# A change to a kernel

A Trainium2 kernel in raw Bass. Each change is traced through the code before it is run; then its result is given, and at the end why.

## The inputs

From the reference program:

~~~python
D_MODEL = 2048
BATCH = 1
SEQ = 256
DEPTH = 2
HEAD_DIM = 64
EPS = 1e-6
NEG = -1e30
A_WIDTH = D_MODEL // 2
A_BLOCKS = 16
A_BLOCK = A_WIDTH // A_BLOCKS
CONV_WIDTH = 4
RG_C = 8.0
B_HEADS = (D_MODEL // 2) // HEAD_DIM
B_WIDTH = B_HEADS * HEAD_DIM
DILATION_PAIRS = ((128, 1), (512, 4), (2048, 16))
EVEN_IN = 2 * A_WIDTH + 3 * B_WIDTH
EVEN_MIX = A_WIDTH + B_WIDTH
C_HEADS = D_MODEL // (2 * HEAD_DIM)
C_QK = HEAD_DIM
C_V = 2 * HEAD_DIM
ODD_IN = C_HEADS * (4 * C_QK + C_V)
ODD_MIX = C_HEADS * C_V
Q_BLOCK = 128
ROPE_THETA = 500000.0
ROT_DIM = HEAD_DIM // 4
D_FF = -(-8 * D_MODEL // (3 * 256)) * 256
N_EVEN = (DEPTH + 1) // 2
N_ODD = DEPTH // 2
kernel_name = "hybrid_rglru_dilated_diffattn_encoder"
~~~

The reference program's inputs, by name, type and shape:

~~~text
x: float32 [1, 256, 2048]
norm_mix_pre: float32 [2, 2048]
norm_mix_post: float32 [2, 2048]
norm_ffn_pre: float32 [2, 2048]
norm_ffn_post: float32 [2, 2048]
ev_w_in: float32 [1, 2048, 5120]
ev_conv_w: float32 [1, 4, 1024]
ev_conv_b: float32 [1, 1024]
ev_w_r: float32 [1, 2, 16, 64, 64]
ev_b_r: float32 [1, 2, 1024]
ev_w_i: float32 [1, 2, 16, 64, 64]
ev_b_i: float32 [1, 2, 1024]
ev_lam: float32 [1, 2, 1024]
ev_w_out: float32 [1, 2048, 2048]
od_w_in: float32 [1, 2048, 6144]
od_lam_q1: float32 [1, 64]
od_lam_k1: float32 [1, 64]
od_lam_q2: float32 [1, 64]
od_lam_k2: float32 [1, 64]
od_subln: float32 [1, 128]
od_w_out: float32 [1, 2048, 2048]
ffn_w_gate: float32 [2, 2048, 5632]
ffn_w_up: float32 [2, 2048, 5632]
ffn_w_down: float32 [2, 5632, 2048]
~~~

## The kernel

This version passes the check below. Parts that the changes do not touch are left out, as marked.

~~~python
import math
from contextlib import ExitStack
import numpy as np
import concourse.bass as bass
from concourse import mybir
F32 = mybir.dt.float32
F32R = mybir.dt.float32r
BF16 = mybir.dt.bfloat16
ALU = mybir.AluOpType
ACT = mybir.ActivationFunctionType
AX = mybir.AxisListType
P = 128
T = 256
NT = T // P
D = 2048
KC = 512
# ... lines 17 to 19 left out
NEG = -1e30
HD = 64
SCALE = HD ** -0.5
ROT = HD // 4
# ... lines 24 to 28 left out
CV = 2 * HD
# ... lines 30 to 40 left out
RG_X = 6
KEYS_SLOT = ((20, 31), (6, 12))
XP = T + CONV - 1
# ... lines 44 to 48 left out
    def __init__(self, kind, b=0, layer=None, slot=None, passes=(0, 3), src=None, what=None, g=0, t=0, c=0, i=0,
                 n=0, u=0, s=0, head=0, head_free=0, v_group=0, evac=None):
        self.kind, self.b, self.layer = kind, b, layer
# ... lines 52 to 61 left out
        self.u, self.n, self.first, self.last, self.layer = u, n, first, last, layer
# ... lines 63 to 67 left out
ENTRIES = ("P1B", "P1A", "d0", "P5A", "d1", "P5B", "P6A", "P6B", "P3B",
# ... lines 69 to 95 left out
        self.layer, self.j, self.index, self.first = layer, j, index, j == 0
# ... lines 97 to 103 left out
        h = 2 * len(DOWNS) * self.index + 2 * DOWNS.index(f"d{j}") + t
        return h % BANKS, h // BANKS
def drains(index, k):
    return (2 * len(DOWNS) * (index + 1) + BANKS - 1 - k) // BANKS
def loads_of(body):
    return FIRST_LOADS[len(EARLY):] if body.first else LOADS
class Part:
    def __init__(self, layer=0, tasks=None, bodies=None, tail=None):
        self.layer, self.tasks, self.bodies, self.tail = layer, tasks, bodies, tail
class Tail:
    def __init__(self, e, m):
        self.e, self.m = e, m
def ahead(u, lead):
    return u + 1 + min(lead, 1 + max(u, 0) // 2)
class Plan:
    def __init__(self):
        self.u = self.n = self.e = self.m = self.heads = self.ropes = 0
        self.stats = self.squares = self.updates = self.xm = 0
        self.y_gains, self.y_counts = {"pool": 0, "dve": 0}, {}
        self.source = {}
        self.ready, self.read, self.pt, self.parts = {}, {}, {}, []
        self.stat, self.update, self.squared, self.y_gained = {}, {}, {}, {}
        self.bodies = 0
        self.place, self.after, self.heads_of, self.head_units, self.x_read, self.wholes, self.last_body = {}, {}, [], [], [], {}, []
        self.last_ups = []
    def slot(self, w, kg, n, first, last, **where):
        self.u += 1
        return Slot(self.u - 1, kg, n, first, last, w, **where)
def mixer_slots(plan, layer):
    slots, evacs, b = [], {}, 2 * layer
    def unit(w, kg, cb, region, first, last):
        slots.append(plan.slot(w, kg, plan.n, first, last, cb=cb, region=region, layer=layer))
        plan.n += last
    if layer == 0:
        order = ([("xr", g, 2 + g) for g in range(2)] + [("gate", g, g) for g in range(2)]
                 + [(w, g, 4 + 2 * i + g) for g in range(2) for i, w in enumerate("qkv")])
        groups, w_in, w_out = 2, "ev_in", "ev_out"
    else:
        columns = {"q": 0, "k": 4, "v": 8}
        order = [(w, g, columns[w] + g) for g in range(4) for w in ("qkv" if g else "qvk")]
        groups, w_in, w_out = 4, "od_in", "od_out"
    def put(slot, front=False, **what):
        task = Task(layer=layer, b=b, **what)
        slots[slot].post.insert(0, task) if front else slots[slot].post.append(task)
        return task
    for kg in range(NC):
# ... lines 150 to 152 left out
    for i, (what, g, cb) in enumerate(order):
# ... lines 154 to 156 left out
            for kg in range(NC):
                unit(w_in, kg, cb, "h", kg == 0, kg == NC - 1)
            s = len(slots) - 1
        head_free = plan.heads + HEADS_OF_GROUP * (g - 1) if g >= 2 else 0
        evacs[what, g] = put(s, kind="evac", what=what, g=g, n=slots[s].n, u=slots[s].u, s=s, head_free=head_free)
        if what in ("q", "k"):
            evacs[what, g].rope = plan.ropes
            plan.ropes += NT
    n_in = len(slots)
    for kg in range(NC):
        for cb in range(NC):
            unit(w_out, kg, cb, "y", True, True)
    for (what, g), evac in evacs.items():
        if what != "v":
            for t in range(NT):
                if (what, g) == ("xr", 0):
                    slots[evac.s + 1].mid.append(Task("T", b, layer, src=what, g=g, t=t, evac=evac))
                else:
                    put(evac.s + 1 + (what in ("q", "k")), kind="T", src=what, g=g, t=t, evac=evac)
    starts = [evacs["v", g].s + 1 + 2 * (layer == 0 and g == 0) for g in range(groups)]
    if layer == 1:
        starts[0] = evacs["k", 0].s + 3
    for s in range(len(slots)):
        for kind, lag in (("s0", 0), ("pt", 1), ("pv", 2), ("s", 0)):
            for g, start in enumerate(starts):
                i = s - start - lag
                if 0 <= i < HEADS_OF_GROUP:
                    task = put(s, kind=kind, g=g, i=i, n=plan.heads + HEADS_OF_GROUP * g + i, v_group=evacs["v", g].n)
                    if kind == "pt" and layer == 1:
                        slots[s].early.append(Task("difference", n=task.n))
    for g, start in enumerate(starts):
        kg = g + 2 if layer == 0 else g
        last_head = plan.heads + HEADS_OF_GROUP * (g + 1) - 1
        if layer == 1:
            put(start + HEADS_OF_GROUP + 1, kind="heads", g=g)
            slots[start + HEADS_OF_GROUP + 2].early.append(Task("heads_scale", g=g))
        for t in range(NT):
            s = n_in if kg == 2 else start + HEADS_OF_GROUP + 2
            if layer == 1 and g < groups - 1:
                s += 1
            task = Task("T", b, layer, src="tok", g=kg, t=t, head=last_head)
            slots[s].post.insert(t if kg == 2 else len(slots[s].post), task)
    plan.heads += HEADS_OF_GROUP * groups
    if layer == 0:
        slot_of = [(12, 17, 21, 25)[i // 2] + 2 * (i % 2) for i in range(AT)]
        for i, s in enumerate(slot_of):
            put(RG_FIRST + i, kind="rg_conv", i=i)
# ... lines 204 to 218 left out
        put(s, kind="zero_keys", i=i)
# ... lines 220 to 256 left out
def boundary_tasks(b):
    return (lambda c, t: Task("update", b, c=c, t=t), lambda c, t: Task("T", b, src="x", g=c, t=t),
# ... lines 259 to 270 left out
        return next(i for i, task in enumerate(tasks) if task.kind == kind and task.u == u)
# ... lines 272 to 279 left out
def boundary(b, before, after):
    update, turn, square = boundary_tasks(b)
    add, y_square, rms_y, y_gain = y_tasks(b)
    s0, s1, s2, s3 = before
    a0, a1, a2, a3, a4, a5 = after
    u = s0.u
    tasks = half(s0, 0, [hi(u + 3)]) + half(s0, 1) + half(s1, 0, [lo(u + 2)], [hi(u + 4), add(s0, 1)])
    tasks += half(s1, 1, [], [lo(u + 3)]) + [add(s1, 0), y_square(s1, 0), hi(u + 5), add(s0, 0)] + half(s2, 0)
    tasks += [y_gain(1, 0, "dve"), lo(u + 4), add(s2, 0)] + half(s3, 0, [y_square(s0, 0)], [y_gain(0, 0, "dve")])
    tasks += [y_square(s2, 0), add(s3, 0), y_square(s3, 0), y_gain(2, 0), rms_y(0)] + half(s2, 1, [], [add(s1, 1)])
    tasks += [y_square(s0, 1), update(0, 0), add(s2, 1), hi(u + 6), lo(u + 5)]
# ... lines 291 to 303 left out
def last_boundary(b, before):
    update, turn, square = boundary_tasks(b)
    add, y_square, rms_y, y_gain = y_tasks(b)
    s0, s1, s2, s3 = before
    u = s0.u
    tasks = half(s0, 0) + [hi(u + 3), lo(u + 2)] + half(s1, 0) + [add(s0, 0), y_square(s0, 0), y_gain(0, 0)]
    tasks += half(s2, 0) + [add(s1, 0), y_square(s1, 0), y_gain(1, 0)] + half(s0, 1)
    tasks += [add(s2, 0), y_square(s2, 0), y_gain(2, 0), lo(u + 3), add(s0, 1), y_square(s0, 1), y_gain(0, 1)]
# ... lines 312 to 318 left out
def with_early_loads(tasks, body):
    ready = max(i for i, task in enumerate(tasks)
                if task.kind == "y_gain" and task.what == "pool" or task.kind == "T" and task.g == 1 and task.t == 1)
    early = [Task("early_load", src=body, what=name) for name in EARLY[:2]]
    return tasks[:ready + 1] + early + tasks[ready + 1:]
def number(plan, tasks):
    for task in tasks:
        if task.kind == "T":
            task.e = plan.e
            plan.e += 1
            if task.src != "x":
                plan.read["tok" if task.src == "tok" else "stage", task.t] = task.e
            key = {"x": ("x", task.b), "tok": ("y", task.layer)}.get(task.src, (task.src, task.layer))
            plan.ready[(*key, task.g, task.t)] = task.e
            plan.source[(*key, task.g, task.t)] = task
            if task.src == "tok":
                task.m = plan.m
                plan.m += 1
            if task.src == "x":
                task.m = plan.xm
                task.update = plan.update.get((task.b, task.g, task.t))
                plan.xm += KT
        elif task.kind == "pt":
            task.e = plan.e
            plan.e += 1
            plan.pt[task.n] = task.e
        elif task.kind in ("rms_x", "rms_y"):
            task.stat, task.sq = plan.stats, plan.squares
            plan.stat[task.kind, task.b, task.t] = plan.stats
            plan.stats += 1
        elif task.kind in ("square", "y_square"):
            task.sq, task.update = plan.squares, plan.update.get((task.b, task.c, task.t))
            task.stat = plan.stat.get(("rms_x", task.b - 1, 0))
            plan.squares += 1
            if task.kind == "y_square":
                plan.squared[task.b, task.slot.cb, task.t] = plan.squares
        elif task.kind == "y_gain":
            task.sq, task.gained = plan.squared[task.b, task.c, task.t], plan.y_gains[task.what]
            plan.y_gained[task.b, task.c, task.t] = task.what, plan.y_gains[task.what]
            plan.y_gains[task.what] += 1
            plan.y_counts[task.b] = dict(plan.y_gains)
        if task.kind in ("evac", "silu"):
            task.stat = plan.stat["rms_x", task.b, 0]
        if task.kind == "update":
# ... lines 363 to 367 left out
        if task.kind in ("evac", "update", "pv", "s", "silu", "gate_up"):
            task.tok_free = [plan.read.get(("tok", t)) for t in range(NT)]
            task.stage_free = [plan.read.get(("stage", t)) for t in range(NT)]
        if task.kind == "s":
            task.prev_pt = plan.pt.get(task.n - 1)
# ... lines 373 to 385 left out
def make_plan():
    plan, before = Plan(), None
    for layer in range(2):
        slots = mixer_slots(plan, layer)
        plan.heads_of.append(plan.heads)
# ... lines 391 to 398 left out
        bodies = [Body(layer, j, plan.bodies + j, plan.u + len(ENTRIES) * j, 0, 0, n_gate)
                  for j in range(NF - 1)]
        for body, after in zip(bodies, bodies[1:]):
            body.next, after.prev = after, body
        plan.head_units.append([slot.u for slot in head])
        plan.last_ups.append(head[-1].u)
        plan.bodies += NF - 1
        plan.last_body.append(plan.bodies - 1)
# ... lines 407 to 410 left out
        tasks = (start + run(slots[n_start:-NC]) + with_early_loads(boundary(2 * layer + 1, slots[-NC:], head[:-2]), bodies[0]) + head_end(head[-2:], bodies[0]))
# ... lines 412 to 415 left out
        turns = [task for task in tasks if task.kind == "T" and task.src == "x" and task.b == b]
        plan.x_read.append((max(task.sq for task in tasks if task.kind == "square" and task.b == b) + 1,
                            max(task.e for task in turns) + 1))
        for task in turns:
            if task.g >= 2:
                plan.wholes[task.e] = len(plan.wholes) + 1
        plan.parts.append(Part(layer, tasks=tasks))
        for j in range(NF - 1):
            body = bodies[j]
# ... lines 425 to 427 left out
        plan.parts.append(Part(layer, bodies=bodies, tail=Tail(plan.e, plan.m)))
# ... lines 429 to 433 left out
        before = [plan.slot("down", 0, plan.n - NC + cb, True, True, cb=cb, region="y", layer=layer) for cb in range(NC)]
# ... lines 435 to 439 left out
    plan.parts.append(Part(tasks=tasks))
# ... lines 441 to 445 left out
def place_loads(plan):
# ... lines 447 to 450 left out
        plan.place[key] = Place(buf, count[buf], [wait[:2] for wait in free[buf]])
# ... lines 452 to 465 left out
    for part in plan.parts:
        for task in part.tasks or ():
# ... lines 468 to 471 left out
        for t in range(NT if part.bodies else 0):
            free[SPILLED + t] = ((("spill", t), part.layer, part.bodies[0].base - 1),)
        for body in part.bodies or ():
# ... lines 475 to 478 left out
        if part.bodies:
            for buf in (POST_GAIN, SPILLED, SPILLED + 1):
                plan.after[part.layer, buf] = [wait[:2] for wait in free[buf]]
def trunk(nc, x, norm_mix_pre, norm_mix_post, norm_ffn_pre, norm_ffn_post,
# ... lines 483 to 485 left out
    plan = make_plan()
# ... lines 487 to 490 left out
    with ExitStack() as ctx:
        def sb(name, shape, dt=F32):
            return ctx.enter_context(nc.sbuf_tensor(name, shape, dt))
        def sem(name):
            return ctx.enter_context(nc.semaphore(name))
# ... lines 496 to 500 left out
        h_hi = sb("h_hi", [P, D // P, T], F32R)
        h_lo = sb("h_lo", [P, D // P, T], F32R)
        y_hi = sb("y_hi", [P, 2 * KT, T], F32R)
        y_lo = sb("y_lo", [P, 2 * KT, T], F32R)
        tok = sb("tok", [P, NT, KC])
        stage = sb("stage", [P, NT, KC])
        with ExitStack() as attention:
            vb = [attention.enter_context(nc.sbuf_tensor(f"vb{i}", [P, NT, KC], F32)) for i in range(2)]
            kz = attention.enter_context(nc.sbuf_tensor("kz", [P, KT, 2, T], F32))
# ... lines 510 to 512 left out
        queries = sb("queries", [P, 2, KT, T])
        prob = sb("prob", [P, 2, T])
        probT = sb("probT", [P, 2, T])
        packed = probT[:, 0, 0:P]
        logc = sb("logc", [P, NT, T])
# ... lines 518 to 522 left out
        rot = sb("rot", [P, 2, KC // HD, ROT])
# ... lines 524 to 528 left out
        rgx = sb("rgx", [P, (RG_X - 2) * T])
# ... lines 530 to 534 left out
        left_hi = {"S1A": y_hi[:, KT:2 * KT, 0:P], "S2A": y_hi[:, KT:2 * KT, P:T], "S3B": h_hi[:, 0:KT, P:T], "S4B": h_hi[:, 2 * KT:3 * KT, P:T]}
        left_lo = {"S1A": y_lo[:, KT:2 * KT, 0:P], "S2A": y_lo[:, KT:2 * KT, P:T], "S3B": h_lo[:, 0:KT, P:T], "S4B": h_lo[:, 2 * KT:3 * KT, P:T]}
# ... lines 537 to 539 left out
        spare = [prob[:, :, :].rearrange("p a b -> p (a b)"), probT[:, :, :].rearrange("p a b -> p (a b)"), rgx[:, 0:KC], rgx[:, KC:2 * KC]]
# ... lines 541 to 545 left out
        rg_x = [gq[:, 1024 + T * i:1024 + T * (i + 1)] for i in range(2)]
        rg_x += [rgx[:, T * i:T * (i + 1)] for i in range(RG_X - 2)]
        rg_h = gq[:, 1536:2048].rearrange("p (d t) -> p d t", d=2)
        flat = yacc[:, :, :].rearrange("p t d -> p (t d)")
        halves = [flat[:, 2048 + 512 * i:2560 + 512 * i] for i in range(4)]
        for flat_buf in (qT[1][:, :, :].rearrange("p k t -> p (k t)"), kz_flat[:, KT * T:2 * KT * T]):
            halves += [flat_buf[:, 0:512], flat_buf[:, 512:1024]]
        halves = [part.rearrange("p (d t) -> p d t", d=2) for part in halves]
        rg_r, rg_i, rg_a, rg_t = [[halves[i], halves[4 + i]] for i in range(4)]
        xT = flat.rearrange("p (k t) -> p k t", k=D // P)
        geluT = flat[:, 0:AT * T].rearrange("p (i t) -> p i t", i=AT)
        ss_y, ss_x = small[:, 0:8].rearrange("p (t c) -> p t c", t=2), small[:, 8:16].rearrange("p (t c) -> p t c", t=2)
        var_y, var_x, rstd_y, rstd_x = small[:, 16:18], small[:, 18:20], small[:, 20:22], small[:, 22:24]
        mx, nmx = small[:, 24:26], small[:, 26:28]
        den = [small[:, 28 + 2 * i:30 + 2 * i] for i in range(2)]
        rden = small[:, 32:34]
        nlam, lam_e, lam_s = small[:, 34:35], small[:, 36:38], small[:, 38:40]
        sub_ss, sub_var, sub_r = small[:, 40:48], small[:, 48:56], small[:, 56:64]
        minus_half = small[:, 64:72]
        nrstd = [small[:, 72 + 2 * i:74 + 2 * i] for i in range(2)]
        acc = [[ctx.enter_context(nc.psum_tensor(f"acc{i}{t}", [P, KC], F32)) for t in range(NT)] for i in range(2)]
        tp = [ctx.enter_context(nc.psum_tensor(f"tp{i}", [P, KT, P], F32)) for i in range(2)]
        sc = ctx.enter_context(nc.psum_tensor("sc", [P, 2, T], F32))
        pv = ctx.enter_context(nc.psum_tensor("pv", [P, 2, T], F32))
        landed = [sem(f"landed{i}") for i in range(BLOCK_RAW)]
        first_landed = [[sem(f"first_landed{u}{k}") for k in range(KT - 1)] for u in range(TILE_UNITS)]
        x0_in = [sem(f"x0_in{k}") for k in range(KT)]
        xT_in = [None] + [sem(f"xT_in{c}") for c in range(1, NC)]
        x0_hi = sem("x0_hi")
        xT_hi = sem("xT_hi")
        xT_lo = sem("xT_lo")
        first_hi = sem("first_hi")
        first_lo = sem("first_lo")
        hi_done = sem("hi_done")
        lo_done = sem("lo_done")
        half_done = sem("half_done")
        unit_done = sem("unit_done")
        acc_free = [[sem(f"acc_free{i}{t}") for t in range(NT)] for i in range(2)]
        tp_done = sem("tp_done")
        tp_free = [sem(f"tp_free{i}") for i in range(2)]
        t_hi = sem("t_hi")
        x_in = [sem(f"x_in{c}") for c in range(NC)]
        ident_in = sem("ident_in")
        par_in = sem("par_in")
        gain_in = sem("gain_in")
        pre_in = sem("pre_in")
# ... lines 592 to 603 left out
        s_done = sem("s_done")
        max_part = sem("max_part")
        nmx_done = sem("nmx_done")
        s_free = sem("s_free")
        exp_done = sem("exp_done")
# ... lines 609 to 617 left out
        o_done = sem("o_done")
# ... lines 619 to 649 left out
        corner, upper = [bank[:, :, :].rearrange("p a b -> p (a b)") for bank in (sc, pv)]
# ... lines 651 to 657 left out
        block = ctx.enter_context(nc.Block())
# ... lines 659 to 678 left out
        def region_of(task):
            t = task.t
            if task.src == "x" or task.g >= 2:
                kt = KT * (task.g if task.src == "x" else task.g - 2)
                return [b[:, kt:kt + KT, t * P:(t + 1) * P] for b in (h_hi, h_lo)]
            return [b[:, KT * task.g:KT * (task.g + 1), t * P:(t + 1) * P] for b in (y_hi, y_lo)]
        def input_tile(e, k):
            bank = tp[e % 2] if k < KT // 2 else (sc, pv)[e % 2][:, :, :].rearrange("p a (b c) -> p (a b) c", b=2)
            return bank[:, k, :]
        @block.sync
        def _(sp):
# ... lines 690 to 718 left out
            def input_chunk(c):
                cols = slice(c * KC, (c + 1) * KC)
                sp.dma_start(xs[:, :, cols], x_rows[:, :, cols]).then_inc(x_in[c], 16)
            def input_T(c):
                tiles = slice(c * KT, (c + 1) * KT)
                sp.dma_start(xT[:, tiles, :], x_T.rearrange("(k p) t -> p k t", p=P)[:, tiles, :]).then_inc(xT_in[c], 16)
            def load_parameters():
# ... lines 726 to 731 left out
                for i, src in enumerate((od_lam_q1, od_lam_k1, od_lam_q2, od_lam_k2)):
                    sp.dma_start(lqk[:, HD * i:HD * (i + 1)], src[0].partition_broadcast(P)).then_inc(par_in, 16)
# ... lines 734 to 736 left out
            def recurrence_weights(i):
                for j, w in enumerate((ev_w_r, ev_w_i)):
                    for half in range(2):
                        p0 = HD * half
                        sp.dma_start(rg_w[i % 2][p0:p0 + HD, 2 * j:2 * j + 2, p0:p0 + HD],
# ... lines 742 to 752 left out
            def block_load(body, name):
                cols, rows = slice((body.j + 1) * KC, (body.j + 2) * KC), slice(body.j * KC, (body.j + 1) * KC)
                k = int(name[1])
                if name[0] == "d":
                    src = weights["down"][body.layer][rows, k * KC:(k + 1) * KC]
# ... lines 758 to 760 left out
            def load_slot(slot):
                block = NF - 1 if slot.w == "down" else slot.kg
                rows = slice(block * KC, (block + 1) * KC)
                src = weights[slot.w][slot.layer][rows, slot.cb * KC:(slot.cb + 1) * KC]
# ... lines 765 to 772 left out
            def task_of(task):
# ... lines 774 to 800 left out
                elif task.kind == "store":
                    cols = slice(task.c * KC, (task.c + task.n) * KC)
                    sp.wait_ge(upd_done, plan.update[4, task.c + task.n - 1, task.t] + 1)
                    sp.dma_start(out_rows[:, task.t, cols], xs[:, task.t, cols]).then_inc(stored, 16)
            for part in plan.parts:
# ... lines 806 to 809 left out
                for body in part.bodies:
# ... lines 811 to 814 left out
        def _(act):
            def tile_hi(kt):
                act.activation(h_hi[:, kt, :], xT[:, kt, :], ACT.Copy, scale=pre[:, 0, kt:kt + 1]).then_inc(xT_hi, 1)
# ... lines 818 to 827 left out
            def chunk_hi(c):
                act.wait_ge(xT_in[c], 16)
                for kt in range(c * KT, (c + 1) * KT):
                    tile_hi(kt)
# ... lines 832 to 860 left out
            def evac(task):
                slot, n = task.n % 2, task.n
                for t in range(NT):
# ... lines 864 to 866 left out
                    if task.what == "v":
                        if task.head_free:
                            act.wait_ge(o_done, task.head_free)
# ... lines 870 to 875 left out
                    act.activation(dst, acc[slot][t][:, :], func, scale=rstd_x[:, t:t + 1]).then_inc(acc_free[slot][t], 1)
            def input_hi(task):
                act.wait_ge(tp_done, task.e + 1)
                dst = region_of(task)[0]
                for k in range(KT):
                    kt = KT * task.g + k
                    act.activation(dst[:, k, :], input_tile(task.e, k), ACT.Copy,
                                   scale=pre[:, task.b, kt:kt + 1]).then_inc(x_hi, 1)
                    if k % 2 and task.e in plan.wholes:
                        for j in (k - 1, k):
                            kt = KT * task.g + j
                            ins = act.activation(yacc[:, task.t, kt * P:(kt + 1) * P], input_tile(task.e, j), ACT.Copy,
                                                 scale=pre[:, task.b, kt:kt + 1])
                        ins.then_inc(whole_done, 1)
            def transposed(task):
# ... lines 891 to 902 left out
                else:
                    if task.evac.head_free:
                        act.wait_ge(o_done, task.evac.head_free)
# ... lines 906 to 909 left out
                        return
                    dst = qT[task.g % 2][:, :, t0:t0 + P]
                act.activation(dst, tp[task.e % 2][:, :, :], ACT.Copy).then_inc(tp_free[task.e % 2], 1)
            def keys_transposed(task):
                t0, src = task.t * P, tp[task.e % 2]
                act.wait_ge(keys_zero, 2 * task.layer + min(task.g, 1) + 1)
                for m in range(2):
                    rows = slice(HD * m, HD * (m + 1))
                    ins = act.activation(keys[task.g % 2][rows, :, m, t0:t0 + P], src[rows, :, :], ACT.Copy)
                ins.then_inc(tp_free[task.e % 2], 1)
            def softmax(task):
                n = task.n
                act.wait_ge(nmx_done, n + 1)
                if n >= 2:
                    act.wait_ge(o_done, n - 1)
                if task.layer == 0:
                    for t in range(NT):
                        ins = act.activation(prob[:, t, :], prob[:, t, :], ACT.Exp, scale=SCALE, bias=nmx[:, t:t + 1],
                                             accum_out=den[n % 2][:, t:t + 1])
                    ins.then_inc(exp_done, 1)
                else:
                    act.wait_ge(tp_done, task.prev_pt + 1)
                    for m in range(2):
                        ins = act.activation(prob[:, m, :], sc[:, m, :], ACT.Exp, scale=SCALE, bias=nmx[:, m:m + 1],
                                             accum_out=den[n % 2][:, m:m + 1])
                    ins.then_inc(exp_done, 1)
            def prob_transposed(task):
                n = task.n
                act.wait_ge(tp_done, task.e + 1)
                if n:
                    act.wait_ge(pv_done, n)
                flat_tp = tp[task.e % 2][:, :, :].rearrange("p a b -> p (a b)")
                flat_pt = probT[:, :, :].rearrange("p a b -> p (a b)")
                cols = 2 * T if task.layer == 0 else T
                act.activation(flat_pt[:, 0:cols], flat_tp[:, 0:cols], ACT.Copy).then_inc(tp_free[task.e % 2], 1)
            def values(task):
                if task.layer == 1:
                    hd, t = task.i // 2, task.i % 2
                    act.wait_ge(o_done, task.n + 1)
                    if task.n > 16:
                        act.wait_ge(sub_sq, task.n - 16)
                    if task.i == 0 and task.g:
                        act.wait_ge(sub_var_done, task.g)
                    act.activation(probT[:, 1, 0:CV], tok[:, t, hd * CV:(hd + 1) * CV], ACT.Square,
                                   accum_out=sub_ss[:, task.i:task.i + 1]).then_inc(sub_sq, 1)
            def parameters(i):
                if i == 0:
                    act.wait_ge(par_T, 1)
                    act.activation(par[:, :], sc[:, :, :].rearrange("p a b -> p (a b)")[:, 0:PAR], ACT.Copy).then_inc(par_sb, 1)
                elif i == 1:
                    act.wait_ge(prep_v, 1)
                    act.activation(poly[:, 0, :], poly[:, 1, :], ACT.Exp, scale=-1.0).then_inc(prep_a, 1)
                    act.wait_ge(prep_v, 4)
                    act.activation(lam_e, lam_s, ACT.Exp).then_inc(prep_a, 1)
            def gates(i):
# ... lines 965 to 970 left out
                for d in range(2):
                    col = AT * d + i
                    act.activation(r[:, d, :], sc[:, d, :], ACT.Tanh, scale=0.5, bias=par[:, C_BR + col:C_BR + col + 1]).then_inc(rg_act, 1)
                    act.activation(gate_i[:, d, :], pv[:, d, :], ACT.Tanh, scale=0.5, bias=par[:, C_BI + col:C_BI + col + 1]).then_inc(rg_act, 1)
                act.wait_ge(rg_act, RG_ACT * i + 4)
                for d in range(2):
                    col = AT * d + i
                    act.activation(a[:, d, :], r[:, d, :], ACT.Exp, scale=hc[:, 1, col:col + 1], bias=hc[:, 1, col:col + 1]).then_inc(rg_act, 1)
                    act.activation(tanh[:, d, :], r[:, d, :], ACT.Tanh, scale=hc[:, 0, col:col + 1], bias=hc[:, 0, col:col + 1]).then_inc(rg_act, 1)
# ... lines 980 to 986 left out
            def task_of(task):
                if task.kind == "T":
# ... lines 989 to 1008 left out
                elif task.kind == "pt":
                    prob_transposed(task)
                elif task.kind == "pv":
# ... lines 1012 to 1018 left out
            def silu(n, u, free):
                for t in range(NT):
                    wait_product(act, u, t)
                    free(t)
                    act.activation(stage[:, t, :], acc[n % 2][t][:, :], ACT.Silu, scale=rstd_x[:, t:t + 1]).then_inc(acc_free[n % 2][t], 1)
# ... lines 1024 to 1026 left out
            def left_high(name, layer):
# ... lines 1028 to 1030 left out
                act.activation(left_hi[name], spare_of[name].rearrange("p (k c) -> p k c", k=KT), ACT.Copy,
                               scale=-1.0 if name[:2] == "S2" else 1.0).then_inc(left_hi_done, 1)
# ... lines 1033 to 1051 left out
            def silu_part(body, t):
# ... lines 1053 to 1057 left out
                act.activation(stage[:, t, :], corner if t else gate_low, ACT.Silu, scale=rstd_x[:, t:t + 1]).then_inc(silu_done[t], 1)
# ... lines 1059 to 1166 left out
            for part in plan.parts:
# ... lines 1168 to 1171 left out
                first_block(part.bodies[0])
                for body in part.bodies[1:]:
                    block(body)
                unload(part.bodies[-1], 2, 0)
                unload(part.bodies[-1], 2, 1)
# ... lines 1177 to 1179 left out
        def _(pe):
            def warm_up():
                pe.wait_ge(zero_done, 2)
                for _ in range(WARM_UP):
                    pe.matmul(acc[1][1][:, 0:T], gq[:, 0:P], gq[:, 0:T], start=True, stop=True)
            def tile_unit(slot):
                u, n = slot.u, slot.n
                for k in range(KT):
                    for j, (a, w) in enumerate(((1, w_hi[u]), (1, w_lo[u]), (0, w_hi[u]))):
# ... lines 1189 to 1192 left out
                        kt = KT * slot.kg + k
                        if u % 2 == 0 and j == 0:
                            pe.wait_ge(*((xT_hi, kt) if kt else (x0_hi, 1)))
                        if u % 2 == 0 and j == 2:
                            pe.wait_ge(xT_lo, kt + 1)
                        for t in range(NT):
                            mm = pe.matmul(acc[n][t][:, :], operand(slot.lhs, a, k, t), w[:, k, :],
                                           start=slot.first and k == 0 and j == 0, stop=False)
                            if k == KT - 1 and j == 2:
                                mm.then_inc(unit_done if t else half_done, 1)
            def product(u, n, lhs, first, last, t, passes=(0, 3), high=None, low=None):
                hi_tile, lo_tile = w_hi[u % HI], w_lo[u % LO]
                for j in range(*passes):
# ... lines 1206 to 1216 left out
                    for k in range(KT):
                        mm = pe.matmul(acc[n % 2][t][:, :], operand(lhs, a, k, t), w[:, k, :],
                                       start=first and k == 0 and j == 0, stop=last and k == KT - 1 and j == 2)
                if passes[1] == 3:
                    mm.then_inc(unit_done if t else half_done, 1)
            def single(u, bank, a_hi, a_lo, start, stop, continues):
                hi_tile, lo_tile = w_hi[u % HI], w_lo[u % LO]
                pe.wait_ge(hi_done, u + 1)
                for j, (a, w) in enumerate(((a_hi, hi_tile), (a_hi, lo_tile), (a_lo, hi_tile))):
                    if j == 1:
                        pe.wait_ge(lo_done, u + 1)
                    for k in range(KT):
                        mm = pe.matmul(bank, a[:, k, :], w[:, k, :], start=start and k == 0 and j == 0, stop=stop and k == KT - 1 and j == 2,
                                       skip_group_check=continues)
                        if k == 0 and j == 0:
                            mm.then_inc(half_done, 1)
                mm.then_inc(unit_done, 1)
            def rows(kg, t):
                return [b[:, kg * KT:(kg + 1) * KT, t * P:(t + 1) * P] for b in (h_hi, h_lo)]
            def transposes(e, pieces):
                if e >= 2:
                    pe.wait_ge(tp_free[e % 2], e // 2)
                for dst, src in pieces:
                    ins = pe.transpose(dst, src, ident[:, :])
                ins.then_inc(tp_done, 1)
            def quarter(e, src, t):
                return [(tp[e % 2][:, k, :], src[:, t, k * P:(k + 1) * P]) for k in range(KT)]
            def task_of(task):
# ... lines 1245 to 1263 left out
                elif task.kind == "T":
# ... lines 1265 to 1269 left out
                    elif task.src == "tok":
                        if task.layer == 0:
                            pe.wait_ge(o_done, task.head + 1)
# ... lines 1273 to 1287 left out
                elif task.kind == "par" and task.i == 0:
                    pe.wait_ge(ident_in, 16)
                    pe.wait_ge(par_in, 16 * 12)
                    pe.transpose(sc[:, :, :].rearrange("p a b -> p (a b)")[:, 0:PAR], packed[0:PAR, :], ident[0:PAR, 0:PAR]).then_inc(par_T, 1)
                elif task.kind == "rg_gates":
                    i = task.i
                    pe.wait_ge(conv_done, i + 1)
                    pe.wait_ge(rgw_in[i % 2], 64 * (i // 2 + 1))
                    if i == 0:
                        pe.wait_ge(par_sb, 1)
                    else:
                        pe.wait_ge(rg_act, RG_ACT * (i - 1) + 4)
                    for j, bank in enumerate((sc, pv)):
                        for d in range(2):
                            mm = pe.matmul(bank[:, d, :], rg_w[i % 2][:, 2 * j + d, :], rg_x[i % RG_X], start=True, stop=True)
                    mm.then_inc(gates_done, 1)
                elif task.kind == "s0":
                    n = task.n
                    if n > 16:
                        pe.wait_ge(exp_done, n)
                    elif n:
                        pe.wait_ge(s_free, n)
                    else:
                        pe.wait_ge(rg_act, RG_ACT * (AT - 1) + 4)
                    if task.i == 0:
                        for src in "qk":
                            for t in range(NT):
                                wait_event(pe, plan.ready[src, task.layer, task.g, t])
                    q, k, kt = qT[task.g % 2], keys[task.g % 2], task.i // 2
                    if task.layer == 0:
                        for t in range(NT):
                            mm = pe.matmul(sc[:, t, :], q[:, kt, t * P:(t + 1) * P], k[:, kt, task.i % 2, :],
# ... lines 1320 to 1327 stand in the diff
                        pe.wait_ge(exp_done, task.n + 1)
                        flat_tp = tp[task.e % 2][:, :, :].rearrange("p a b -> p (a b)")
                        transposes(task.e, [(flat_tp[:, j * T + t * P:j * T + (t + 1) * P], prob[:, t, j * P:(j + 1) * P])
                                            for j in range(2) for t in range(NT)])
                    else:
                        pe.wait_ge(att_done, task.n - 16 + 1)
                        transposes(task.e, [(tp[task.e % 2][:, j, :], prob[:, 0, j * P:(j + 1) * P]) for j in range(2)])
                elif task.kind == "pv":
                    n = task.n
                    wait_event(pe, plan.pt[n])
                    if n:
                        pe.wait_ge(o_done, n)
                    if task.i == 0:
                        for t in range(NT):
                            wait_acc(pe, task.v_group, t)
                    v = vb[task.g % 2]
                    if task.layer == 0:
                        for t in range(NT):
                            for j in range(2):
                                mm = pe.matmul(pv[:, 0, t * HD:(t + 1) * HD], probT[:, j, t * P:(t + 1) * P],
                                               v[:, j, task.i * HD:(task.i + 1) * HD], start=j == 0, stop=j == 1)
                    else:
                        flat_pt, hd = probT[:, 0, :], task.i // 2
                        for j in range(2):
                            mm = pe.matmul(pv[:, 0, 0:CV], flat_pt[:, j * P:(j + 1) * P], v[:, j, hd * CV:(hd + 1) * CV],
                                           start=j == 0, stop=j == 1)
                    mm.then_inc(pv_done, 1)
            warm_up()
            for part in plan.parts:
                if part.tasks:
                    for task in part.tasks:
                        task_of(task)
                    continue
                def down_operand(e, t, ready):
                    pe.wait_ge(*ready)
                    transposes(e + t, quarter(e + t, tok, t))
                def quarter_product(body, name):
# ... lines 1365 to 1367 left out
                    if name[:2] == "P1":
# ... lines 1369 to 1372 left out
                        bank, a, start = corner, rows(first, 0), opens
                    elif name[:2] == "P2":
                        if opens:
                            pe.wait_ge(copied["P1"], body.index + 1)
                        bank, a, start = gate_low, rows(second, 0), False
# ... lines 1378 to 1385 left out
                    elif name[:2] == "P4":
                        if opens:
                            pe.wait_ge(copied["P7"], body.index + 1)
                        bank, a, start = corner, rows(second, 1), False
# ... lines 1390 to 1402 left out
                def down(body, j):
                    u = body.u[f"d{j}"]
                    hi_tile, lo_tile = w_hi[u % HI], w_lo[u % LO]
                    for t in range(NT):
# ... lines 1407 to 1415 left out
                        for i, (a, w) in enumerate(((y_hi, hi_tile), (y_hi, lo_tile), (y_lo, hi_tile))):
# ... lines 1417 to 1420 left out
                            for kt in range(KT):
                                mm = pe.matmul(down_banks[k], a[:, kt, t * P:(t + 1) * P], w[:, kt, :],
                                               start=body.first and i == 0 and kt == 0, stop=i == 2 and kt == KT - 1,
                                               skip_group_check=not body.first)
                        mm.then_inc(unit_done if t else half_done, 1)
# ... lines 1426 to 1472 left out
                first_block(part.bodies[0])
                for body in part.bodies[1:]:
                    block(body)
                for t in range(NT):
                    down_operand(part.tail.e, t, (tok_ready[t], part.bodies[-1].index + 1))
        @block.vector
        def _(dve):
            def tile_lo(kt):
                dve.wait_ge(*((xT_hi, kt) if kt else (x0_hi, 1)))
                dve.scalar_tensor_tensor(h_lo[:, kt, :], xT[:, kt, :], pre[:, 0, kt:kt + 1], h_hi[:, kt, :].bitcast(F32),
# ... lines 1483 to 1494 left out
            def chunk_lo(c):
                for kt in range(c * KT, (c + 1) * KT):
                    tile_lo(kt)
# ... lines 1498 to 1516 left out
            def left_total(name, layer):
# ... lines 1518 to 1543 left out
                if name[:2] == "S1":
                    ins = dve.tensor_tensor(s1, s1, s3, ALU.subtract)
                elif name[:2] == "S3":
                    ins = dve.tensor_tensor(s3, s2, s3, ALU.subtract)
                elif name[:2] == "S2":
                    ins = dve.tensor_tensor(s2, s1, s2, ALU.add)
                else:
                    ins = dve.tensor_tensor(s4, s2, s4, ALU.subtract)
                ins.then_inc(left_sum, 1)
# ... lines 1553 to 1559 left out
            def input_lo(task):
                hi_ap, lo_ap = region_of(task)
                for k in range(KT):
                    kt = KT * task.g + k
# ... lines 1564 to 1566 left out
                    ins = dve.scalar_tensor_tensor(lo_ap[:, k, :], input_tile(task.e, k), pre[:, task.b, kt:kt + 1],
                                                   hi_ap[:, k, :].bitcast(F32), ALU.mult, ALU.subtract)
                ins.then_inc(tp_free[task.e % 2], 1)
            def mean(task):
# ... lines 1571 to 1577 left out
                dve.tensor_reduce(var, sums, AX.X, ALU.add).then_inc(var_part, 1)
                dve.wait_ge(var_part, task.stat + 1)
                dve.tensor_scalar(var, var, 1.0 / D, EPS, ALU.mult, ALU.add).then_inc(var_done, 1)
            def update(task):
# ... lines 1582 to 1587 left out
                cols = slice(task.c * KC, (task.c + 1) * KC)
# ... lines 1589 to 1591 left out
            def y_gain(task):
                dve.wait_ge(sq_done, task.sq)
                dve.wait_ge(gain_in, 16 * task.b)
                cols = slice(task.c * KC, (task.c + 1) * KC)
                y = yacc[:, task.t, cols]
                dve.tensor_tensor(y, y, post_gain[:, cols], ALU.mult).then_inc(yg_dve, 1)
            def add_output(n, u, cb, start, t):
                wait_product(dve, u, t)
                y, a = yacc[:, t, cb * KC:(cb + 1) * KC], acc[n % 2][t][:, :]
                if start:
                    dve.tensor_copy(y, a).then_inc(acc_free[n % 2][t], 1)
                else:
                    dve.tensor_tensor(y, a, y, ALU.add).then_inc(acc_free[n % 2][t], 1)
            def softmax(task):
                n = task.n
                dve.wait_ge(s_done, n + 1)
                if n:
                    dve.wait_ge(exp_done, n)
                if task.layer == 0:
                    if n:
                        dve.wait_ge(tp_done, task.prev_pt + 1)
                    for t in range(NT):
                        ins = dve.tensor_tensor_reduce(prob[:, t, :], sc[:, t, :], logc[:, t, :], 1.0, 3.0 * NEG,
                                                       ALU.add, ALU.max, mx[:, t:t + 1])
                    ins.then_inc(s_free, 1)
                    dve.wait_ge(s_free, n + 1)
                else:
                    dve.tensor_reduce(mx, sc[:, :, :], AX.X, ALU.max).then_inc(max_part, 1)
                    dve.wait_ge(max_part, n - 16 + 1)
                dve.tensor_scalar(nmx, mx, -SCALE, None, ALU.mult).then_inc(nmx_done, 1)
            def difference(task):
                n, k = task.n, 3 * (task.n - 16)
                dve.wait_ge(exp_done, n + 1)
                if k:
                    dve.wait_ge(att_done, n - 16)
                dve.reciprocal(rden, den[n % 2]).then_inc(att_part, 1)
                dve.wait_ge(att_part, k + 1)
                dve.tensor_tensor(rden[:, 1:2], rden[:, 1:2], nlam, ALU.mult).then_inc(att_part, 1)
                dve.tensor_scalar(prob[:, 0, :], prob[:, 0, :], rden[:, 0:1], None, ALU.mult).then_inc(att_part, 1)
                dve.wait_ge(att_part, k + 3)
                dve.scalar_tensor_tensor(prob[:, 0, :], prob[:, 1, :], rden[:, 1:2], prob[:, 0, :], ALU.mult, ALU.add).then_inc(att_done, 1)
            def values(task):
                n = task.n
                dve.wait_ge(pv_done, n + 1)
                for t in range(NT):
                    if task.i == 0 and task.tok_free[t] is not None:
                        dve.wait_ge(tp_done, task.tok_free[t] + 1)
                if task.layer == 0:
                    if n:
                        dve.wait_ge(o_done, n)
                    dve.reciprocal(rden, den[n % 2]).then_inc(rden_done, 1)
                    dve.wait_ge(rden_done, n + 1)
                    for t in range(NT):
                        ins = dve.tensor_scalar(tok[:, t, task.i * HD:(task.i + 1) * HD], pv[:, 0, t * HD:(t + 1) * HD],
                                                rden[:, t:t + 1], None, ALU.mult)
                    ins.then_inc(o_done, 1)
                else:
                    hd, t = task.i // 2, task.i % 2
                    dve.tensor_copy(tok[:, t, hd * CV:(hd + 1) * CV], pv[:, 0, 0:CV]).then_inc(o_done, 1)
# ... lines 1651 to 1655 left out
            def heads_scale(g):
                dve.wait_ge(sub_rstd, g + 1)
                for i in range(HEADS_OF_GROUP):
                    o = tok[:, i % 2, i // 2 * CV:(i // 2 + 1) * CV]
                    ins = dve.scalar_tensor_tensor(o, o, sub_r[:, i:i + 1], sub_gain[:, :], ALU.mult, ALU.mult)
                ins.then_inc(heads_done, 1)
# ... lines 1662 to 1688 left out
            def task_of(task):
                if task.kind == "T":
# ... lines 1691 to 1728 left out
                elif task.kind == "heads":
                    heads_mean(task.g)
                elif task.kind == "pv":
# ... lines 1732 to 1741 left out
            def prep(ins):
                ins.then_inc(prep_v, 1)
                v[0] += 1
                dve.wait_ge(prep_v, v[0])
            def parameters(i):
                lam = par[:, C_LAM:C_LAM + 2 * AT]
                e, s, z, q = poly[:, 0, :], poly[:, 1, :], poly[:, 2, :], poly[:, 3, :]
                if i == 0:
# ... lines 1750 to 1752 left out
                    for j in range(2):
                        prep(dve.tensor_tensor_reduce(prob[:, j, 0:HD], lqk[:, 2 * HD * j:2 * HD * j + HD],
                                                      lqk[:, 2 * HD * j + HD:2 * HD * (j + 1)], 1.0, 0.0, ALU.mult, ALU.add,
# ... lines 1756 to 1873 left out
            for section in plan.parts:
# ... lines 1875 to 1878 left out
                first_block(section.bodies[0])
                for body in section.bodies[1:]:
                    block(body)
                gated(section.bodies[-1], 0)
                gated(section.bodies[-1], 1)
# ... lines 1884 to 1886 left out
        def _(pool):
# ... lines 1888 to 1897 left out
            def y_gain(task):
                pool.wait_ge(sq_done, task.sq)
                pool.wait_ge(gain_in, 16 * task.b)
                cols = slice(task.c * KC, (task.c + 1) * KC)
                y = yacc[:, task.t, cols]
                pool.tensor_tensor(y, y, post_gain[:, cols], ALU.mult).then_inc(yg_pool, 1)
            def rotate(task):
                for t in range(NT):
# ... lines 1906 to 1912 left out
                    heads = stage[:, t, :].rearrange("p (h e) -> p h e", e=HD)
                    h2 = ROT // 2
                    table = ropes[:, t, :].rearrange("p (o e) -> p o e", o=1)
                    def per_head(a, b):
                        return table[:, :, a:b].broadcast_to([P, KC // HD, b - a])
                    pool.tensor_tensor(rot[:, 0], heads[:, :, 0:ROT], per_head(0, ROT), ALU.mult).then_inc(rope_part, 1)
                    pool.tensor_tensor(rot[:, 1, :, 0:h2], heads[:, :, h2:ROT], per_head(ROT, ROT + h2), ALU.mult).then_inc(rope_part, 1)
                    pool.tensor_tensor(rot[:, 1, :, h2:ROT], heads[:, :, 0:h2], per_head(ROT + h2, 2 * ROT), ALU.mult).then_inc(rope_part, 1)
                    pool.wait_ge(rope_part, k + 3)
                    pool.tensor_tensor(heads[:, :, 0:ROT], rot[:, 0], rot[:, 1], ALU.add).then_inc(rope_done, 1)
            def convolve(i):
# ... lines 1924 to 1934 left out
                tmp, x_i = prob[:, 1, :], rg_x[i % RG_X]
                def tap(j, dst):
# ... lines 1937 to 1939 left out
                    pool.tensor_scalar(dst, xrT[:, i, j:j + T], *args).then_inc(conv_part, 1)
# ... lines 1941 to 1955 left out
            def task_of(task):
# ... lines 1957 to 1966 left out
                elif task.kind == "heads":
# ... lines 1968 to 1972 left out
            pool.memset(xrT[:, :, CONV // 2 + T:XP], 0.0).then_inc(zero_done, 1)
# ... lines 1974 to 1987 left out
            for section in plan.parts:
                for task in section.tasks or ():
                    task_of(task)
                for body in section.bodies or ():
# ... lines 1992 to 1995 left out
def log_counts():
    pairs = ((128, 1), (512, 4), (2048, 16))
    t, k = np.meshgrid(np.arange(T), np.arange(T), indexing="ij")
    count = sum(((t - k) % d == 0) & (abs(t - k) <= w // 2) for w, d in pairs)
    return np.where(count > 0, np.log(np.maximum(count, 1)) / SCALE, NEG).astype(np.float32)
def rope_tables():
    inv = np.float32(500000.0) ** (-np.arange(0, ROT, 2, dtype=np.float32) / np.float32(ROT))
    angle = (np.arange(T, dtype=np.float32)[:, None] * inv[None, :]).astype(np.float32)
# ... lines 2004 to 2008 left out
def kernel(**inputs):
# ... lines 2010 to 2018 left out
    arrays["x_T"] = np.ascontiguousarray(arrays["x"][0].T)
# ... lines 2020 to 2025 left out
~~~

## The check

Each version is built for the chip and then run in the instruction-level simulator with its race detector on. The run must end, and the outputs must be finite and agree with the reference within bounds. A version can fail by a data race, a semaphore race, a deadlock, NaN or inf, wrong values, a read of memory that it has not written, or a refusal by the build. The simulator fills memory that was never written with NaN and refuses most reads of bytes that still belong to an earlier tile. The race detector takes semaphore waits and drains, with what follows from them, as order. Queue order serves between TensorE's matmuls and transposes, except in the row-tile case below; on another engine it does not order a compute instruction's write after an earlier compute instruction's read, whatever the distance. It also counts as data races, when nothing orders them, two engines on one PSUM bank and 32-partition quadrant, reads included; two matmuls from different row tiles of one tiling mode into one bank and quadrant; and two Pool instructions in which different Q7 cores both read or both write the same 16 partitions, the cores being counted from each operand's start partition. A wait on an engine's compute instruction covers its earlier compute instructions. Most reads of SBUF or PSUM bytes last written under another tensor's name are refused, padding included.

## Change 1, to the kernel above

~~~diff
--- before.py
+++ after.py
@@ -1320,8 +1320,10 @@
                                            start=True, stop=True)
                     else:
                         t = task.i % 2
-                        mm = pe.matmul(sc[:, :, :].rearrange("p m t -> p (m t)"), q[:, kt, t * P:(t + 1) * P],
-                                       k[:, kt, :, :].rearrange("p m t -> p (m t)"), start=True, stop=True)
+                        for m in range(2):
+                            rows = slice(m * HD, (m + 1) * HD)
+                            mm = pe.matmul(sc[:, m, :], q[rows, kt, t * P:(t + 1) * P], k[rows, kt, m, :],
+                                           start=True, stop=True)
                     mm.then_inc(s_done, 1)
                 elif task.kind == "pt":
                     if task.layer == 0:
~~~

### Trace

1. The single hunk is in the layer-1 branch of task `s0` on TensorE. One matmul into the flattened `sc` becomes two, `m` = 0 and 1, writing `sc[:, m, :]` from `q[rows, kt, t * P:(t + 1) * P]` and `k[rows, kt, m, :]` with `rows = slice(m * HD, (m + 1) * HD)`. It touches the PSUM tensor `sc`, `qT`, `keys`, the local name `rows`, and the carrier of `mm.then_inc(s_done, 1)`.

2. Shapes and legality. HD = 64, so `rows` is 0:64, then 64:128. The stationary operand is 64 partitions by 128 columns; the moving operand is 64 partitions by T = 256. The output is 128 partitions by 256 fp32, under the 512 limit. Both operands start on the same partition, 0 or 64, and the output starts at partition 0. The Trainium skill, "TensorE: Matmul & The Clock Gate", states that the row tile position follows the operands' start partition, at 0, 32, 64 or 96. The tiles are (0, 0) and (64, 0), both allowed positions.

3. Values. `keys_transposed` writes `keys[task.g % 2][rows, :, m, t0:t0 + P]` with `rows = slice(HD * m, HD * (m + 1))`, after waiting on `keys_zero`. The old product contracted over 128 partitions, with the other half of each map zeroed. The new product for map m contracts only over the half that holds data, so the sums are equal. Every byte now read was read by the old matmul under the same name, behind `wait_event(pe, plan.ready[src, task.layer, task.g, t])`. For i = 0, 3, 7, `kt, t` is (0, 0), (1, 1), (3, 1), inside KT = 4 and NT = 2.

4. Does the name `rows` clash with `def rows(kg, t)`? The assignment makes `rows` local to the TensorE `task_of`. `quarter_product` is defined outside `task_of` and its `rows(first, 0)` still finds the function. The printed branches of `task_of` do not call it; lines 1245 to 1287 are mostly left out and are not judged here.

5. Written-bits. `sc` is `[P, 2, T]` fp32: 2 × 256 × 4 = 2048 bytes per partition, the size of one bank. `sc[:, 0, :]` is bytes 0 to 1023 and `sc[:, 1, :]` bytes 1024 to 2047. The second `start=True` clears the bank's bits but keeps its data. Each matmul is a complete group and nothing accumulates afterwards, so map 0's scores survive.

6. Semaphores. `s_done` still rises by one per task, now on the m = 1 matmul. Layer-1 heads run n = 16 to 47. VectorE's `dve.wait_ge(s_done, n + 1)` waits for 17 at the first, 32 at n = 31 and 48 at the last, as before. A wait on the second matmul covers the first, so `dve.tensor_reduce(mx, sc[:, :, :], ...)` follows both writes; ScalarE's Exp follows through `nmx_done`.

7. Earlier readers of `sc`. At n = 16, `pe.wait_ge(s_free, n)` precedes both matmuls; from n = 17, `pe.wait_ge(exp_done, n)` does. That Exp followed `nmx_done`, which followed `max_part`, so the previous head's two readers have finished before m = 0 starts. The diff removes no wait.

8. The two new matmuls against each other: are they ordered? At n = 16, m = 0 runs in the row tile at partition 0 and m = 1 in the row tile at partition 64, both 64 rows by 128 columns, hence one tiling mode. Both write partitions 0 to 127, all four quadrants, in the 2 KiB of `sc` from step 5. All eight PSUM tensors (four `acc`, two `tp`, `sc`, `pv`) are 2048 bytes and fill the eight banks, so `sc` occupies one bank. The loop body holds only the slice and the matmul: no increment on m = 0, no wait and no drain before m = 1.

9. Only queue order stands between them, and the check excludes queue order across row tiles. The Trainium skill, "PSUM — Partial Sum Buffer", states that different row tiles cannot access one bank at the same time, that software must synchronise them, and that two such writes of one tiling mode into one bank and quadrant raise the collision error. Disjoint columns do not help, since the conflict unit is bank and quadrant. The pair is unordered at n = 16 and at each head through 47.

10. Other TensorE neighbours. The transposes of `pt` write `tp` and the value matmuls write `pv`, both other banks. Consecutive `s0` tasks are separated by the `exp_done` wait. No SBUF or PSUM allocation grows.

11. Weighing. Operands are legal, values and counts are preserved, and cross-engine order on `sc` holds. The fault in steps 8 and 9 is independent of schedule: two row tiles write one bank and quadrant with nothing between them. Layer 0 is unchanged, so the first layer-1 score task, n = 16, should be where the race detector reports a PSUM bank conflict. A refusal at build time is the less likely alternative.

Verdict before the run: it fails with a data race (chance of passing: 4 in 100).

### Result

The version failed with a data race.

~~~text
PsumBankConflict: PSUM bank conflict (core 0): PE WRITE(sc) and the earlier PE WRITE(sc) both use PSUM bank 6, partitions 0-31, and nothing orders them: the earlier instruction is PE instruction #5079 and engine PE is only synchronized with PE instructions through #5054. PSUM collision: two Tensor Engine matmuls from different row tiles (stationary operands at SBUF partitions 0 and 64, tiling mode 64x128) write the same PSUM bank quadrant (partitions 0-127 and 0-127) without ordering. The PE array runs different row tiles of one tiling mode concurrently; on trn2 this is NRT error 1004 (PSUM_COLLISION) at 4 or more fp32 columns per matmul and silently wrong sums at 1-2 columns.
Prior Instruction I-11921 :  PE Matmult wait:S[tp_free1]>=39 out=[dt.float32@sc_set:[[512, 128], [1, 256]]] in=[dt.float32@gx_set:[[2072, 64], [1, 256]], dt.float32@queries_set:[[2048, 64], [1, 128]]] start_tensor_calc=True stop_tensor_calc=True tile_size=(64, 128) tile_position=(0, 0) 
Current Instruction I-11922 :  PE Matmult out=[dt.float32@sc_set+256:[[512, 128], [1, 256]]] in=[dt.float32@gx_set+132864:[[2072, 64], [1, 256]], dt.float32@queries_set+131072:[[2048, 64], [1, 128]]] start_tensor_calc=True stop_tensor_calc=True tile_size=(64, 128) tile_position=(64, 0)  update:S[s_done]++1
~~~

## Trying a fix

Steps 8 and 9 found this fault: I-11921, tile (0, 0), and I-11922, tile (64, 0), write `sc`, bank 6; PE #5079 is unsynchronized, coverage ending at #5054. The second matmul needs a completion wait on the first; a separate semaphore leaves `s_done` unchanged.

~~~diff
--- before.py
+++ after.py
@@ -603,4 +603,5 @@
         rope_done = sem("rope_done")
         s_done = sem("s_done")
+        map0_done = sem("map0_done")
         max_part = sem("max_part")
         nmx_done = sem("nmx_done")
@@ -1323,6 +1324,10 @@
                         for m in range(2):
                             rows = slice(m * HD, (m + 1) * HD)
+                            if m:
+                                pe.wait_ge(map0_done, n - 16 + 1)
                             mm = pe.matmul(sc[:, m, :], q[rows, kt, t * P:(t + 1) * P], k[rows, kt, m, :],
                                            start=True, stop=True)
+                            if m == 0:
+                                mm.then_inc(map0_done, 1)
                     mm.then_inc(s_done, 1)
                 elif task.kind == "pt":
~~~

Map 0 raises `map0_done` on completion and map 1 waits for 1 at n = 16 through 32 at n = 47, so the two row tiles are ordered. Each later increment follows the preceding wait on TensorE, so the count is safe. `s_done` still rises once per head, and the `exp_done` wait separates heads. No memory grows. The remaining risks are one more semaphore among those left out and a later hidden fault; both look small. Chance of passing: 92 in 100.

The patched version passed the check.

The run confirms that the added wait clears the conflict at each layer-1 head and that the outputs agree with the reference; the patched version was not run on a chip. The patch cures the fault and keeps both half-height products. It gives up the overlap of the two row tiles. The forecast's end point, n = 47, rests on the left-out `HEADS_OF_GROUP`. The printed lines show no second place to mend.

## Why change 1 failed

The deciding rule, from the Trainium skill, "PSUM — Partial Sum Buffer", is that different row tiles of one tiling mode may not write one bank and quadrant without synchronisation. Before the change one full-height matmul wrote both maps, and layer 0's two matmuls into `sc` still use all 128 rows, one row tile, so queue order protects them.

A chip would be harmed too (not run): that page reports error 1004 from 4 fp32 columns per matmul, and these write 256.

The trace in hindsight. The trace's verdict was right. Steps 8 and 9 decided it, and they hold.

The result settles step 11's doubt, since the build accepted the 64-row operands. The patched version keeps the `rows` assignment and passes, which closes step 4. The message does not print n, so n = 16 is likely rather than shown.

Step 3 rested on left-out lines for the zeroed key halves and KT = 4; the patched version's agreement with the reference supports its values. The range 16 to 47 in steps 6 and 9 rested on the unprinted `HEADS_OF_GROUP`.

To carry over. When two matmuls of one tiling mode come from different row tiles, as when a full-height matmul is split by partitions, check that they write different PSUM banks or different quadrants, or that the second waits for the first's completion, because disjoint columns of one bank and quadrant still collide.
